# A change to a kernel

A Trainium2 kernel in Tile. Each change is traced through the code before it is run; then its result is given, and at the end why.

## The inputs

From the reference program:

~~~python
D_MODEL = 1024
BATCH = 1
SEQ = 256
DEPTH = 2
N_MIXERS = 2
N_A_LAYERS = (DEPTH + 1) // 2
N_B_LAYERS = DEPTH // 2
D_FF = ((8 * D_MODEL // 3 + 127) // 128) * 128
CHUNK = 128
A_DIM = 2 * D_MODEL
A_HEADS = 8
A_HEAD_DIM = A_DIM // A_HEADS
POOL_WINDOWS = (2, 4, 8, 16)
B_GROUPS = len(POOL_WINDOWS)
B_DIM = D_MODEL
B_GROUP_DIM = B_DIM // B_GROUPS
EPS = 1e-6
kernel_name = "hybrid_sgu_pool_macaron"
_first_inputs = setup_inputs
_narrow_inputs = setup_inputs
_drawn_inputs = setup_inputs
def setup_inputs(seed: int = 0) -> dict:
    key = jax.random.key(seed)
    ks = jax.random.split(key, 16)
    f32 = jnp.float32
    nrm = lambda k, shape, fan_in: jax.random.normal(k, shape, f32) * (fan_in ** -0.5)
    gain = lambda k, shape: 1.0 + 0.02 * jax.random.normal(k, shape, f32)
    return {
        "x": jax.random.normal(ks[0], (BATCH, SEQ, D_MODEL), f32),
        "ffn_norm": gain(ks[1], (DEPTH, 2, D_MODEL)),
        "ffn_w_in": nrm(ks[2], (DEPTH, 2, D_MODEL, 2 * D_FF), D_MODEL),
        "ffn_w_out": nrm(ks[3], (DEPTH, 2, D_FF, D_MODEL), D_FF),
        "mix_norm": gain(ks[4], (DEPTH, D_MODEL)),
        "a_w_in": nrm(ks[5], (N_A_LAYERS, D_MODEL, 2 * A_DIM), D_MODEL),
        "a_v_norm": gain(ks[6], (N_A_LAYERS, A_DIM)),
        "a_w_s": nrm(ks[7], (N_A_LAYERS, A_HEADS, CHUNK, CHUNK), CHUNK),
        "a_b_s": 1.0 + 0.02 * jax.random.normal(ks[8], (N_A_LAYERS, A_HEADS, CHUNK), f32),
        "a_w_out": nrm(ks[9], (N_A_LAYERS, A_DIM, D_MODEL), A_DIM),
        "b_w_in": nrm(ks[10], (N_B_LAYERS, D_MODEL, B_DIM), D_MODEL),
        "b_w_grp": nrm(ks[11], (N_B_LAYERS, B_GROUPS, B_GROUP_DIM, B_GROUP_DIM), B_GROUP_DIM),
        "b_scale": gain(ks[12], (N_B_LAYERS, B_DIM)),
        "b_w_out": nrm(ks[13], (N_B_LAYERS, B_DIM, D_MODEL), B_DIM),
        "final_norm": gain(ks[14], (D_MODEL,)),
    }
def setup_inputs(seed=0):
    import zlib
    import numpy as np
    out = dict(_first_inputs(seed))
    spreads = {}
    factors = {'ffn_norm': 3.848,
     'mix_norm': 3.021,
     'a_v_norm': 7.393,
     'a_b_s': 5.636,
     'b_scale': 5.43,
     'final_norm': 2.873}
    for name, (base, spread) in spreads.items():
        noise = np.random.default_rng([zlib.crc32(name.encode()), seed]).standard_normal(out[name].shape)
        drawn = base * np.exp(spread * noise) if base else spread * noise
        out[name] = __import__('jax').numpy.asarray(drawn.astype(out[name].dtype))
    for name, factor in factors.items():
        out[name] = (out[name] * factor).astype(out[name].dtype)
    return out
def setup_inputs(seed=0):
    out = dict(_narrow_inputs(seed))
    wider = {'a_v_norm': 4.45, 'a_b_s': 4.11, 'b_scale': 5.43, 'final_norm': 3.24}
    for name, times in wider.items():
        mean = out[name].mean()
        out[name] = (mean + times * (out[name] - mean)).astype(out[name].dtype)
    return out
def setup_inputs(seed=0):
    import zlib
    import numpy as np
    out = dict(_drawn_inputs(seed))
    spreads = {}
    factors = {}
    for name, (base, spread) in spreads.items():
        noise = np.random.default_rng([zlib.crc32(name.encode()), seed]).standard_normal(out[name].shape)
        drawn = base * np.exp(spread * noise) if base else spread * noise
        out[name] = __import__('jax').numpy.asarray(drawn.astype(out[name].dtype))
    for name, factor in factors.items():
        out[name] = (out[name] * factor).astype(out[name].dtype)
    return out
~~~

## The kernel

This version passes the check below.

~~~python
import math
from contextlib import ExitStack
import numpy as np
import concourse.bass as bass
import concourse.tile as tile
from concourse import mybir
from concourse.masks import make_identity
from concourse._compat import with_exitstack
F32 = mybir.dt.float32
F32R = mybir.dt.float32r
AF = mybir.ActivationFunctionType
ALU = mybir.AluOpType
P = 128
D = 1024
S = 256
FF = 2816
DEPTH = 2
EPS = 1e-6
NT = S // P
KD = D // P
A_DIM = 2 * D
HEADS = 8
HD = A_DIM // HEADS
WINDOWS = (2, 4, 8, 16)
NG = len(WINDOWS)
GD = D // NG
NCH = FF // 256
NA = 2 * A_DIM // 512
FFN_R = (0.5, None)
GELU_C = math.sqrt(2.0 / math.pi)
MIX_R = ((math.sqrt(0.044715), GELU_C, 0.5), ())
RAW_BUFS = 4
W_BUFS = 8
LAG = 4
LAG_MIX = 2
LAG_END = 2
PACE = 3
LOW = 2
HOP = 3
GATE = 10
T2K = 8
BATCH = 2
TURN = 6
TURN_MIX = 3
WAY = 14
LEFT, RIGHT = (tuple((t, h) for t in range(NT)) for h in range(2))
@with_exitstack
def trunk_kernel(
    ctx: ExitStack,
    tc: tile.TileContext,
    x_in: bass.AP,
    ffn_norm0: bass.AP,
    ffn_norm: bass.AP,
    ffn_w_in: bass.AP,
    ffn_w_out: bass.AP,
    mix_norm: bass.AP,
    a_w_in: bass.AP,
    a_v_norm: bass.AP,
    a_ws: bass.AP,
    a_bs: bass.AP,
    a_w_out: bass.AP,
    b_w_in: bass.AP,
    b_w_grp: bass.AP,
    b_scale: bass.AP,
    b_w_out: bass.AP,
    final_norm: bass.AP,
    band: bass.AP,
    inv_cnt: bass.AP,
    out: bass.AP,
):
    nc = tc.nc
    V, A, G, PE = nc.vector, nc.scalar, nc.gpsimd, nc.tensor
    const = ctx.enter_context(tc.tile_pool(name="const", bufs=1))
    rawp = ctx.enter_context(tc.tile_pool(name="rawp", bufs=RAW_BUFS))
    wp = ctx.enter_context(tc.tile_pool(name="wp", bufs=W_BUFS))
    hp = ctx.enter_context(tc.tile_pool(name="hp", bufs=1))
    gp = ctx.enter_context(tc.tile_pool(name="gp", bufs=24))
    sq = ctx.enter_context(tc.tile_pool(name="sq", bufs=2))
    hbm = ctx.enter_context(tc.tile_pool(name="hbm", bufs=2, space=bass.MemoryType.DRAM))
    tmp = ctx.enter_context(tc.tile_pool(name="tmp", bufs=2))
    tiny = ctx.enter_context(tc.tile_pool(name="tiny", bufs=4))
    pm = ctx.enter_context(tc.tile_pool(name="pm", bufs=6, space=bass.MemoryType.PSUM))
    pt = ctx.enter_context(tc.tile_pool(name="pt", bufs=2, space=bass.MemoryType.PSUM))
    x = [const.tile([P, D], F32, name=f"x{t}") for t in range(NT)]
    ident = const.tile([P, P], F32, name="ident")
    neg_half = const.tile([P, 1], F32, name="neg_half")
    gcol = const.tile([P, KD], F32, name="gcol")
    fl = "p k t -> p (k t)"
    def f32(ap):
        return ap.bitcast(F32)
    def t2k(name):
        return tmp.tile([P, 512], F32, name=name, tag="t2k", bufs=T2K)
    def g_tile(name, cols=None):
        return gp.tile(cols or [P, 2, S], F32R, name=name, tag="g2k")
    pending = []
    state = {"in": False, "cool": 0, "hush": 0, "loaded": 0, "half": 0, "piece": 0, "taken": 0, "free": 0}
    def later(n, fn):
        pending.append([n, fn])
    def tick(flush=False):
        if state["in"]:
            return
        state["in"] = True
        for p in pending:
            p[0] -= 1
        state["cool"] -= 1
        state["hush"] -= 1
        while True:
            due = [p for p in pending if flush or p[0] <= 0]
            if not due:
                break
            pending.remove(due[0])
            due[0][1]()
        pump()
        state["in"] = False
    def mm3(acc, ah, al, bh, bl, start, stop):
        PE.matmul(acc, lhsT=ah, rhs=bh, start=start, stop=False)
        PE.matmul(acc, lhsT=ah, rhs=bl, start=False, stop=False)
        PE.matmul(acc, lhsT=al, rhs=bh, start=False, stop=stop)
        tick()
    halves = []
    def by_unit(units):
        halves.extend(u[:, e * 1024:(e + 1) * 1024] for u in units for e in range(2))
    def by_pair(chunks):
        by_unit([c[u] for u in range(2) for c in chunks[:2]])
        by_unit([u for c in chunks[2:] for u in c])
    def by_column(units, lag):
        cut = len(units) - lag
        by_unit(units[:cut])
        halves.extend(u[:, e * 1024:(e + 1) * 1024] for e in range(2) for u in units[cut:])
    for i in range(DEPTH):
        j = i // 2
        (by_pair if i else lambda cs: by_unit(sum(cs, [])))([[ffn_w_in[2 * i, c, u] for u in range(2)] for c in range(NCH)])
        by_column([ffn_w_out[2 * i, u] for u in range(NCH)], LAG)
        if i % 2 == 0:
            by_pair([[a_w_in[j, c, u] for u in range(2)] for c in range(NA)])
            by_column([a_w_out[j, u] for u in range(A_DIM // 256)], LAG_MIX)
        else:
            by_unit([b_w_in[j, 0, u] for u in range(2)] + [b_w_grp[j]])
            by_unit([b_w_in[j, 1, u] for u in range(2)])
            by_column([b_w_out[j, u] for u in range(4)], LAG_MIX)
        by_pair([[ffn_w_in[2 * i + 1, c, u] for u in range(2)] for c in range(NCH)])
        by_column([ffn_w_out[2 * i + 1, u] for u in range(NCH)], LAG if i + 1 < DEPTH else LAG_END)
    raws, ws_ = {}, {}
    n_halves = len(halves)
    def fetch(parts=1):
        n = state["loaded"]
        if n == n_halves:
            return
        state["loaded"] += 1
        raws[n] = rawp.tile([P, 1024], F32, name="raw", tag="raw")
        w = 1024 // parts
        for e in range(parts):
            nc.sync.dma_start(raws[n][:, e * w:(e + 1) * w], halves[n][:, e * w:(e + 1) * w])
    def pieces(n):
        return 2 if n < 4 else 1
    def split_piece(now=False):
        n, q = state["half"], state["piece"]
        if q == 0:
            ws_[n] = tuple(wp.tile([P, 1024], F32R, name=f"w{e}", tag=f"w{e}") for e in ("hi", "lo"))
        hi, lo = ws_[n]
        raw = raws[n]
        w = 1024 // pieces(n)
        c = slice(q * w, (q + 1) * w)
        A.copy(hi[:, c], raw[:, c])
        last = q + 1 == pieces(n)
        state["half"], state["piece"] = (n + 1, 0) if last else (n, q + 1)
        def low():
            V.tensor_tensor(lo[:, c], raw[:, c], f32(hi[:, c]), op=ALU.subtract)
            if last:
                fetch()
        lows.append((n, low))
        later(LOW, lambda: run_low(low))
        if now:
            run_low(low)
    lows = []
    def run_low(low):
        while any(f is low for _, f in lows):
            lows.pop(0)[1]()
    def ahead():
        return state["half"] < min(n_halves, state["free"] + W_BUFS)
    def pump():
        if state["cool"] <= 0 and state["hush"] <= 0 and ahead():
            split_piece()
            state["cool"] = PACE if state["half"] - state["taken"] > 2 else PACE - 1
    def take(whole=True):
        n = state["taken"]
        state["taken"] += 1
        while whole and state["half"] <= n:
            assert state["half"] < state["free"] + W_BUFS
            split_piece()
        while whole and lows and lows[0][0] <= n:
            lows.pop(0)[1]()
        return ws_[n]
    def release():
        def f():
            state["free"] += 1
        later(1, f)
    def load_gain(src):
        g = tmp.tile([P, D], F32, name="gain", tag="gain")
        nc.sync.dma_start(g, src.partition_broadcast(P))
        return g
    def rsqrt(ms, tag):
        o = tiny.tile([P, 1], F32, name=tag, tag=tag, bufs=2)
        G.tensor_tensor(o, ms, neg_half, op=ALU.pow)
        return o
    def scaled(a, b, name):
        o = tiny.tile([P, 1], F32, name=name, tag="scaled", bufs=12)
        V.tensor_scalar(o, a, b, None, op0=ALU.mult)
        return o
    def split(ps, hi, lo, gap=1):
        A.copy(hi, ps)
        low = lambda: V.tensor_tensor(lo, ps, f32(hi), op=ALU.subtract)
        if gap:
            later(gap, low)
        else:
            low()
    def square(t, c):
        sq = t2k("sq")
        a = tiny.tile([P, 1], F32, name="ssq", bufs=6)
        A.activation(sq[:, :c.stop - c.start], x[t][:, c], AF.Square, scale=1.0 / 32.0, accum_out=a)
        return a
    def rstd(t, parts):
        ms = tiny.tile([P, 1], F32, name="ms")
        V.tensor_scalar(ms, parts[0], parts[1], EPS, op0=ALU.add, op1=ALU.add)
        return rsqrt(ms, f"rstd{t}")
    def norm_T(gain, factors, across=(), back=TURN):
        hT = [[None, None, None, []] for _ in range(NT)]
        ssq = {0: [], 1: []}
        def tiles(t, h):
            if h == 0:
                for e, n in enumerate(("hh", "hl")):
                    hT[t][e] = hp.tile([P, KD * P], F32R, name=f"{n}{t}", tag=f"{n}{t}")
            return hT[t][:2]
        def stat(t, h):
            ssq[t].append(square(t, slice(h * 512, (h + 1) * 512)))
            if h == 1:
                later(1, lambda: rows(t))
        def rows(t):
            r = hT[t][2] = rstd(t, ssq[t])
            later(1, lambda: hT[t][3].extend(scaled(r, r if f is None else f, f"r{t}") for f in factors))
        def first(t, h):
            ps = pt.tile([P, 4, P], F32, name="tp", tag="tp")
            for e in range(4):
                k = 4 * h + e
                PE.transpose(ps[:, e, :], x[t][:, k * P:(k + 1) * P], ident)
            c = slice(h * 512, (h + 1) * 512)
            hh, hl = tiles(t, h)
            xs = t2k("xs")
            g = gcol[:, 4 * h:4 * h + 4].unsqueeze(2).to_broadcast([P, 4, P])
            V.tensor_tensor(xs.rearrange("p (k t) -> p k t", k=4), ps, g, op=ALU.mult)
            def fin():
                A.copy(hh[:, c], xs)
                V.tensor_tensor(hl[:, c], xs, f32(hh[:, c]), op=ALU.subtract)
            return fin
        def half(t, h):
            c = slice(h * 512, (h + 1) * 512)
            xs = t2k("xs")
            V.tensor_tensor(xs, x[t][:, c], gain[0][:, c], op=ALU.mult)
            state["hush"] = 4
            def turn():
                ps = pt.tile([P, 512], F32, name="tp", tag="tp")
                for k in range(4):
                    PE.transpose(ps[:, k * P:(k + 1) * P], xs[:, k * P:(k + 1) * P], ident)
                hh, hl = tiles(t, h)
                split(ps, hh[:, c], hl[:, c])
                later(2, lambda: stat(t, h))
            def move():
                z = sq.tile([P, 4, 4, 32], F32, name="gq", tag="gq")
                V.transpose(z.rearrange("p q k i -> p k q i"), xs.rearrange("p (k q j) -> p k q j", k=4, q=4))
                e = sq.tile([P, 4, 4, 32], F32, name="ge", tag="ge")
                quadrants(z.rearrange("p q k i -> p q (k i)"), [e[32 * q:32 * q + 32].rearrange("p a k i -> p a (k i)") for q in range(4)], P, back)
                later(WAY, lambda: take_in(e))
            def take_in(e):
                hh, hl = (o[:, c].rearrange("p (k a i) -> p a k i", k=4, a=4) for o in tiles(t, h))
                A.copy(hh, e)
                later(1, lambda: V.tensor_tensor(hl, e, f32(hh), op=ALU.subtract))
            if (t, h) in across:
                later(1, move)
                later(2, lambda: stat(t, h))
            else:
                later(4, turn)
        return half, first, stat, hT
    def proj_in(chunks, hT, use, start):
        whole = state["taken"] > 0
        order = [(c, t, 4 * h) for h in range(2) for t in range(NT) for c in range(start)]
        order += [(c, t, 4 * h) for c in range(start, chunks) for t in range(NT) for h in range(2)]
        w, pss = {}, {}
        for c, t, k0 in order:
            if (c, t) not in pss:
                pss[c, t] = pm.tile([P, 512], F32, name="mm", tag="mm")
            for k in range(k0, k0 + 4):
                if (c, k // 2) not in w:
                    w[c, k // 2] = take(whole or c > 0)
                wh, wl = w[c, k // 2]
                cs = slice((k % 2) * 512, (k % 2 + 1) * 512)
                mm3(pss[c, t], hT[t][0][:, k * P:(k + 1) * P], hT[t][1][:, k * P:(k + 1) * P], wh[:, cs], wl[:, cs], k == 0, k == KD - 1)
                if t == NT - 1 and k % 2 == 1:
                    release()
            if k0:
                use(c, t, pss[c, t])
    def proj_out(n, lhs, scale, half, lag, tail=False):
        acc = [[pm.tile([P, 512], F32, name="mm", tag="mm") for _ in range(2)] for _ in range(NT)]
        left, right = slice(0, 512), slice(512, 1024)
        w = {}
        def part(u, t, c, a, u0, u1):
            e = c.start // 512
            if (u, e) not in w:
                w[u, e] = take()
            for j in range(2):
                k = 2 * u + j
                hi, lo = (o[:, j * 512 + c.start % 512:][:, :c.stop - c.start] for o in w[u, e])
                mm3(a, *lhs(k, t), hi, lo, k == 2 * u0, k == 2 * u1 - 1)
            if t == NT - 1 and c.stop % 512 == 0:
                release()
        def add(t, c, a):
            V.scalar_tensor_tensor(x[t][:, c], a, scale(t), x[t][:, c], op0=ALU.mult, op1=ALU.add)
        cut = n - lag
        split_sum = (NT - 1, 1) if tail else None
        for u in range(cut):
            for t in range(NT):
                for e, c in enumerate((left, right)):
                    part(u, t, c, acc[t][e], 0, cut if (t, e) == split_sum else n)
        if tail:
            later(2, lambda: add(NT - 1, right, acc[-1][1]))
            order = [(t, c, acc[t][e], 0) for t in range(NT) for e, c in enumerate((left, right))][:-1]
            for c in (slice(512, 768), slice(768, 1024)):
                order.append((NT - 1, c, pm.tile([P, 512], F32, name="mm", tag="mm")[:, 0:256], cut))
        else:
            order = [(t, c, acc[t][e], 0) for e, c in enumerate((left, right)) for t in range(NT)]
        for t, c, a, u0 in order:
            for u in range(cut, n):
                part(u, t, c, a, u0, n)
            add(t, c, a)
            half(t, c.start // 512)
    def quadrants(squares, to, n, turn):
        d = hbm.tile([P, 4, n], F32, name="dq", tag="dq")
        nc.sync.dma_start(d, squares)
        src = d.rearrange("(a j) q n -> q j a n", a=4)
        def back():
            for q in range(4):
                nc.sync.dma_start(to[q], src[q])
        later(turn, back)
    def turned(n, out, trip, closing=False):
        squares = {}
        def put(c, t, src):
            b, m = c // BATCH, min(BATCH, n - c // BATCH * BATCH)
            if b not in squares:
                squares[b] = sq.tile([P, 4, m, 2, NT, 32], F32, name="gq", tag="gq")
            V.transpose(
                squares[b][:, :, c % BATCH, :, t, :].rearrange("p q k i -> p k q i"),
                src.rearrange("p (k q j) -> p k q j", k=2, q=4),
            )
            if t == NT - 1 and c % BATCH == m - 1:
                later(2, lambda: move(b, m))
        def move(b, m):
            e = sq.tile([P, 4, m, 2, NT, 32], F32, name="ge", tag="ge")
            to = "p c k t i -> p (c k t i)"
            for q in range(4):
                for a in range(4):
                    (G if a % 2 else nc.sync).dma_start(e[32 * q:32 * q + 32, a].rearrange(to), squares[b][32 * a:32 * a + 32, q].rearrange(to))
            if closing and b == (n - 1) // BATCH:
                G.drain()
            for c in range(m):
                later(trip + 3 * c, lambda c=c: take_in(b * BATCH + c, e[:, :, c]))
        def take_in(c, e):
            hi, lo = g_tile("gh"), g_tile("gl")
            src = e.rearrange("p a k t i -> p a (k t) i")
            to = "p k (t a i) -> p a (k t) i"
            h, l = (x.rearrange(to, t=NT, a=4) for x in (hi, lo))
            A.copy(h, src)
            later(1, lambda: V.tensor_tensor(l, src, f32(h), op=ALU.subtract))
            out[c] = hi, lo
        return put
    def ffn(i, hT, half, start, tail=False):
        gT, rh, r2 = {}, {}, {}
        put = turned(NCH, gT, 32, closing=tail)
        def use(c, t, ps):
            if c == 0:
                rh[t], r2[t] = hT[t][3]
            th = tmp.tile([P, 256], F32, name="th", tag="c1k", bufs=2)
            A.activation(th, ps[:, 0:256], AF.Tanh, scale=rh[t])
            def mul():
                s = tmp.tile([P, 256], F32, name="s", tag="c1k", bufs=2)
                V.scalar_tensor_tensor(s, th, 1.0, ps[:, 0:256], op0=ALU.add, op1=ALU.mult)
                g = tmp.tile([P, 256], F32, name="g", tag="g1k", bufs=4)
                V.scalar_tensor_tensor(g, s, r2[t], ps[:, 256:512], op0=ALU.mult, op1=ALU.mult)
                later(1, lambda: put(c, t, g))
            later(1, mul)
        proj_in(NCH, hT, use, start)
        def lhs(k, t):
            hi, lo = gT[k // 2]
            return hi[:, k % 2, t * P:(t + 1) * P], lo[:, k % 2, t * P:(t + 1) * P]
        proj_out(NCH, lhs, lambda t: 0.25, half, LAG_END if tail else LAG, tail)
    def prep_a(j):
        vn = load_gain(a_v_norm[j, 0:D])
        wm = tmp.tile([P, HEADS, P], F32, name="wm", tag="wm", bufs=1)
        nc.sync.dma_start(wm, a_ws[j])
        bs = tiny.tile([P, HEADS], F32, name="bs", bufs=1)
        nc.sync.dma_start(bs, a_bs[j])
        G.affine_select(
            out=wm, in_=wm, compare_op=ALU.is_ge, fill=0.0, base=0,
            pattern=[[0, HEADS], [1, P]], channel_multiplier=-1,
        )
        return [vn], wm, bs
    def mixer_a(j, hT, half, prep, next_gain):
        vn_g, wm, bs = prep
        vn_g.append(load_gain(a_v_norm[j, D:2 * D]))
        r, vs, ssq, yT, ws, k_sq, k_th, half_r, rv = {}, {}, {0: [], 1: []}, {}, {}, {}, {}, {}, {}
        def gelu2(ps, t, o, after=None):
            a = t2k("ga")
            A.activation(a, ps, AF.Square, scale=k_sq[t])
            def s1():
                V.scalar_tensor_tensor(a, a, 1.0, ps, op0=ALU.add, op1=ALU.mult)
                later(HOP, s2)
            def s2():
                A.activation(o, a, AF.Tanh, scale=k_th[t])
                later(HOP, s3)
            def s3():
                V.scalar_tensor_tensor(o, o, 1.0, ps, op0=ALU.add, op1=ALU.mult)
                if after:
                    later(HOP, lambda: after(a))
            later(HOP, s1)
        def v_scale(t):
            ms = ssq[t][0]
            for q in ssq[t][1:]:
                s2 = tiny.tile([P, 1], F32, name="ssum")
                V.tensor_tensor(s2, ms, q, op=ALU.add)
                ms = s2
            hr2 = tiny.tile([P, 1], F32, name="hr2")
            V.tensor_scalar(hr2, r[t], r[t], 0.5, op0=ALU.mult, op1=ALU.mult)
            m = tiny.tile([P, 1], F32, name="msv")
            V.tensor_scalar(m, ms, hr2, EPS, op0=ALU.mult, op1=ALU.add)
            q = rsqrt(m, "rv")
            def fin():
                rv[t] = tiny.tile([P, 1], F32, name=f"rvr{t}", bufs=1)
                V.tensor_scalar(rv[t], q, r[t], 0.5, op0=ALU.mult, op1=ALU.mult)
                later(0, lambda: gate_weights(t, 0))
            later(1, fin)
        def gate_weights(t, q):
            wsh, wsl = g_tile("wsh", [P, 4, P]), g_tile("wsl", [P, 4, P])
            A.activation(wsh, wm[:, 4 * q:4 * q + 4, :], AF.Copy, scale=rv[t])
            for e in range(4):
                ws[t, 4 * q + e] = wsh[:, e, :], wsl[:, e, :]
            def low():
                V.scalar_tensor_tensor(wsl, wm[:, 4 * q:4 * q + 4, :], rv[t], f32(wsh), op0=ALU.mult, op1=ALU.subtract)
            later(1, low)
        def use(c, t, ps):
            if c == 0:
                r[t] = hT[t][2]
                k_sq[t], k_th[t], half_r[t] = hT[t][3]
            if c < 4:
                v = t2k("v")
                def after(sq):
                    a = tiny.tile([P, 1], F32, name="ssv", bufs=8)
                    A.activation(sq, v, AF.Square, scale=1.0 / 64.0, accum_out=a)
                    ssq[t].append(a)
                    vg = t2k("vg")
                    G.tensor_tensor(vg, v, vn_g[c // 2][:, (c % 2) * 512:(c % 2 + 1) * 512], op=ALU.mult)
                    vh, vl = g_tile("vh", [P, 512]), g_tile("vl", [P, 512])
                    later(HOP, lambda: split(vg, vh, vl, HOP))
                    vs[c, t] = vh, vl
                    if c == 3:
                        later(1, lambda: v_scale(t))
                gelu2(ps, t, v, after)
                return
            q = c - 4
            u = us[q, t] = t2k("u")
            gelu2(ps, t, u)
            if t == 0 and q == 1:
                for t_ in range(NT):
                    later(6 + t_, lambda t_=t_: gate_weights(t_, 1))
                later(8, next_gain)
            if t == NT - 1:
                for t_ in range(NT):
                    later(GATE + t_, lambda t_=t_: gate(q, t_))
        us = {}
        put = turned(HEADS, yT, 24)
        def gate(q, t):
            vh, vl = vs[q, t]
            pg = pt.tile([P, 512], F32, name="tp", tag="tp")
            for e in range(2):
                cs = slice(e * HD, (e + 1) * HD)
                mm3(pg[:, cs], *ws[t, 2 * q + e], vh[:, cs], vl[:, cs], True, True)
            def mul():
                for e in range(2):
                    hd = 2 * q + e
                    cs = slice(e * HD, (e + 1) * HD)
                    y = tmp.tile([P, HD], F32, name="y", tag="g1k", bufs=4)
                    V.scalar_tensor_tensor(y, pg[:, cs], bs[:, hd:hd + 1], us[q, t][:, cs], op0=ALU.add, op1=ALU.mult)
                    later(1 + e, lambda hd=hd, y=y: put(hd, t, y))
            later(3, mul)
        proj_in(NA, hT, use, 2)
        def lhs(k, t):
            hi, lo = yT[k // 2]
            return hi[:, k % 2, t * P:(t + 1) * P], lo[:, k % 2, t * P:(t + 1) * P]
        proj_out(A_DIM // 256, lhs, lambda t: half_r[t], half, LAG_MIX)
    def prep_b(j):
        braw = tmp.tile([P, NG, 384], F32, name="braw", tag="wm", bufs=1)
        nc.sync.dma_start(braw, band)
        sc = tiny.tile([P, KD], F32, name="sc", bufs=1)
        nc.sync.dma_start(sc, b_scale[j])
        return braw, sc
    def mixer_b(j, hT, half, prep, next_gain):
        braw, sc = prep
        ic = tmp.tile([P, NG, S], F32, name="gain", tag="gain")
        nc.sync.dma_start(ic.rearrange("p g t -> p (g t)"), inv_cnt.partition_broadcast(P))
        later(3, next_gain)
        bm = []
        def bands():
            for g in range(NG):
                b = g_tile("bm", [P, 384])
                A.copy(b, braw[:, g, :])
                bm.append(b)
        later(10, bands)
        ph, plo = {}, {}
        def use(c, t, ps):
            h, l = g_tile("ph", [P, 512]), g_tile("pl", [P, 512])
            r = hT[t][2]
            A.activation(h, ps, AF.Copy, scale=r)
            ph[c, t], plo[c, t] = h, l
            later(1, lambda: V.scalar_tensor_tensor(l, ps, r, f32(h), op0=ALU.mult, op1=ALU.subtract))
            if t == NT - 1:
                for e in range(2):
                    later(3 + e, lambda g=2 * c + e: pools(g))
                    later(8 + 2 * e, lambda g=2 * c + e: group(g))
            if c == 0 and t == NT - 1:
                grp.extend(take() for _ in range(2))
        pool, yT, grp = {}, {}, []
        def pools(g):
            ps = pt.tile([P, 2, S], F32, name="tp", tag="tp")
            for m in range(2):
                c, cs = g // 2, slice((g % 2) * 256 + m * P, (g % 2) * 256 + (m + 1) * P)
                PE.matmul(ps[:, m, :], lhsT=ph[c, 0][:, cs], rhs=bm[g][:, 0:S], start=True, stop=False)
                PE.matmul(ps[:, m, :], lhsT=plo[c, 0][:, cs], rhs=bm[g][:, 0:S], start=False, stop=False)
                PE.matmul(ps[:, m, P:S], lhsT=ph[c, 1][:, cs], rhs=bm[g][:, S:S + P], start=False, stop=False)
                PE.matmul(ps[:, m, P:S], lhsT=plo[c, 1][:, cs], rhs=bm[g][:, S:S + P], start=False, stop=True)
            pf = t2k("pf").rearrange("p (k t) -> p k t", k=2)
            for m in range(2):
                V.tensor_tensor(pf[:, m, :], ps[:, m, :], ic[:, g, :], op=ALU.mult)
            h, l = g_tile("qh"), g_tile("ql")
            later(1, lambda: split(pf.rearrange(fl), h.rearrange(fl), l.rearrange(fl)))
            pool[g] = h, l
        def group(g):
            gh, gl = grp[g // 2]
            ps = pt.tile([P, 2, S], F32, name="tp", tag="tp")
            for m in range(2):
                for k in range(2):
                    base = g % 2 * 512 + k * 256 + m * P
                    w_h, w_l = gh[:, base:base + P], gl[:, base:base + P]
                    mm3(ps[:, m, :], w_h, w_l, pool[g][0][:, k, :], pool[g][1][:, k, :], k == 0, k == 1)
            h, l = g_tile("gh"), g_tile("gl")
            for m in range(2):
                s_ = sc[:, 2 * g + m:2 * g + m + 1]
                A.activation(h[:, m, :], ps[:, m, :], AF.Copy, scale=s_)
            def low():
                for m in range(2):
                    s_ = sc[:, 2 * g + m:2 * g + m + 1]
                    V.scalar_tensor_tensor(l[:, m, :], ps[:, m, :], s_, f32(h[:, m, :]), op0=ALU.mult, op1=ALU.subtract)
            later(1, low)
            yT[g] = h, l
            if g % 2 == 1:
                release()
        def lhs(k, t):
            hi, lo = yT[k // 2]
            return hi[:, k % 2, t * P:(t + 1) * P], lo[:, k % 2, t * P:(t + 1) * P]
        proj_in(2, hT, use, 0)
        proj_out(4, lhs, lambda t: 1.0, half, LAG_MIX)
    def final_norm_of(gain):
        xl, xr, ssq = {}, {}, {0: [], 1: []}
        def half(t, h):
            n = len(ssq[t])
            last = t == NT - 1
            c = [slice(0, 512), slice(512, 768) if last else slice(512, 1024), slice(768, 1024)][n]
            done = c.stop == D
            ssq[t].append(square(t, c))
            if n < 2:
                (xr if n else xl)[t] = t2k("xs")
            to = xr[t][:, c.start - 512:c.stop - 512] if n else xl[t]
            V.tensor_tensor(to, x[t][:, c], gain[0][:, c], op=ALU.mult)
            if not done:
                if n == 1:
                    e = tiny.tile([P, 1], F32, name="sse")
                    V.tensor_tensor(e, ssq[t][0], ssq[t][1], op=ALU.add)
                    ssq[t][0] = e
                return
            r = rstd(t, [ssq[t][0], ssq[t][n]])
            ol, or_ = t2k("o"), t2k("o")
            V.tensor_scalar(ol, xl[t], r, None, op0=ALU.mult)
            nc.sync.dma_start(out[t * P:(t + 1) * P, 0:512], ol)
            A.activation(or_[:, 0:320], xr[t][:, 0:320], AF.Copy, scale=r)
            V.tensor_scalar(or_[:, 320:512], xr[t][:, 320:512], r, None, op0=ALU.mult)
            nc.scalar.dma_start(out[t * P:(t + 1) * P, 512:1024], or_)
        return half
    E = mybir.EngineType
    with tc.manual_schedule(engines={E.PE, E.Activation, E.DVE, E.Pool, E.SP}):
        def load_x(t, h):
            c = slice(h * 512, (h + 1) * 512)
            nc.sync.dma_start(x[t][:, c], x_in[t * P:(t + 1) * P, c])
        nc.scalar.dma_start(gcol, ffn_norm0)
        load_x(0, 0)
        load_x(0, 1)
        fetch(2)
        load_x(1, 0)
        fetch(2)
        fetch()
        load_x(1, 1)
        fetch()
        warm = tmp.tile([P, 512], mybir.dt.bfloat16, name="warm", tag="t2k", bufs=T2K)
        V.memset(warm, 0.0)
        wps = pm.tile([P, 512], F32, name="mm", tag="mm")
        def keep_warm(n):
            for _ in range(n):
                PE.matmul(wps, lhsT=warm[:, 0:P], rhs=warm, start=True, stop=True)
        make_identity(nc, ident)
        G.memset(neg_half, -0.5)
        table = tiny.tile([P, 1], F32, name="table")
        A.activation(table, neg_half, AF.Tanh)
        keep_warm(6)
        _, first, stat, hT = norm_T(None, FFN_R)
        f0 = first(0, 0)
        f1 = first(0, 1)
        f0()
        for _ in range(2):
            split_piece(True)
        keep_warm(6)
        state["hush"] = 8
        def second():
            f = first(1, 0)
            for _ in range(2):
                split_piece(True)
            f()
            f1()
        def third():
            for _ in range(2):
                split_piece(True)
            f = first(1, 1)
            for _ in range(2):
                split_piece(True)
            f()
        later(1, second)
        later(4, third)
        later(7, lambda: [stat(0, h) for h in range(2)])
        later(9, lambda: [stat(1, h) for h in range(2)])
        def gain_of(src):
            g = []
            return g, lambda: g.append(load_gain(src))
        prep = []
        for i in range(DEPTH):
            g, get = gain_of(mix_norm[i])
            half, _, _, nxt = norm_T(g, MIX_R[i % 2], LEFT + (RIGHT if i % 2 == 0 else ()))
            later(120, get)
            later(150, lambda: prep.append((prep_a if i % 2 == 0 else prep_b)(i // 2)))
            ffn(2 * i, hT, half, 2 if i else 1)
            hT = nxt
            g, get = gain_of(ffn_norm[i, 1])
            half, _, _, nxt = norm_T(g, FFN_R, RIGHT, TURN_MIX)
            (mixer_a if i % 2 == 0 else mixer_b)(i // 2, hT, half, prep[i], get)
            hT = nxt
            g, get = gain_of(ffn_norm[i + 1, 0] if i + 1 < DEPTH else final_norm)
            later(120, get)
            if i + 1 < DEPTH:
                half, _, _, nxt = norm_T(g, FFN_R, LEFT + RIGHT)
            else:
                half, nxt = final_norm_of(g), None
            ffn(2 * i + 1, hT, half, 2, tail=i + 1 == DEPTH)
            hT = nxt
        tick(flush=True)
def _band():
    m = np.zeros((P, NG, 384), np.float32)
    inv = np.zeros((NG, S), np.float32)
    t = np.arange(S)
    for g, w in enumerate(WINDOWS):
        cnt = np.minimum(t + 1, w)
        inv[g] = (1.0 / cnt).astype(np.float32)
        s = np.arange(S)[:, None]
        full = ((s <= t[None]) & (s > t[None] - w)).astype(np.float32)
        full -= np.diag(cnt).astype(np.float32)
        m[:, g, :S] = full[:P]
        m[:, g, S:] = full[P:, P:]
    return m, inv.reshape(-1)
def _layout(inputs):
    a = {k: np.asarray(v) for k, v in inputs.items()}
    o = {}
    o["x"] = a["x"].reshape(S, D)
    o["ffn_norm0"] = a["ffn_norm"][0, 0].reshape(KD, P).T
    o["ffn_norm"] = a["ffn_norm"]
    w = a["ffn_w_in"].reshape(2 * DEPTH, 2, 4, P, 2, NCH, 256)
    o["ffn_w_in"] = w.transpose(0, 5, 1, 3, 2, 4, 6).reshape(2 * DEPTH, NCH, 2, P, 2048)
    def rows(w, n):
        k = w.shape[-2] // 256
        return w.reshape(n, k, 2, P, 2, 512).transpose(0, 1, 3, 4, 2, 5).reshape(n, k, P, 2048)
    def cols(w):
        n, c = w.shape[0], w.shape[-1] // 512
        return w.reshape(n, 2, 4, P, c, 512).transpose(0, 4, 1, 3, 2, 5).reshape(n, c, 2, P, 2048)
    o["ffn_w_out"] = rows(a["ffn_w_out"], 2 * DEPTH)
    o["mix_norm"] = a["mix_norm"]
    w = a["a_w_in"]
    o["a_w_in"] = cols(np.concatenate([w[..., A_DIM:], w[..., :A_DIM]], axis=-1))
    o["a_v_norm"] = a["a_v_norm"]
    o["a_w_s"] = a["a_w_s"].transpose(0, 3, 1, 2)
    o["a_b_s"] = a["a_b_s"].transpose(0, 2, 1)
    o["a_w_out"] = rows(a["a_w_out"], a["a_w_out"].shape[0])
    o["b_w_in"] = cols(a["b_w_in"])
    n = a["b_w_grp"].shape[0]
    o["b_w_grp"] = a["b_w_grp"].reshape(n, NG, 2, P, GD).transpose(0, 3, 1, 2, 4).reshape(n, P, 2048)
    o["b_scale"] = a["b_scale"].reshape(n, KD, P).transpose(0, 2, 1)
    o["b_w_out"] = rows(a["b_w_out"], n)
    o["final_norm"] = a["final_norm"]
    o["band"], o["inv_cnt"] = _band()
    return {k: np.ascontiguousarray(v) for k, v in o.items()}
def kernel(**inputs):
    import concourse.bacc as _bacc
    from concourse.bass_utils import run_bass_kernel_spmd as _run
    nc = _bacc.Bacc("TRN2", target_bir_lowering=False, num_devices=1)
    arrays, args = {}, []
    for name, a in _layout(inputs).items():
        arrays[f"in_{name}"] = a
        args.append(nc.dram_tensor(f"in_{name}", a.shape, mybir.dt.from_np(a.dtype), kind="ExternalInput").ap())
    args.append(nc.dram_tensor("out_0", (S, D), F32, kind="ExternalOutput").ap())
    with tile.TileContext(nc) as tc:
        trunk_kernel(tc, *args)
    r = _run(nc, [arrays], core_ids=[0])
    return r.results[0]["out_0"].reshape(1, S, D)
~~~

## The check

Each version is built for the chip and then run in the instruction-level simulator with its race detector on. The run must end, and the outputs must be finite and agree with the reference within bounds. A version can fail by a data race, a semaphore race, a deadlock, NaN or inf, wrong values, a read of memory that it has not written, or a refusal by the build. The simulator fills memory that was never written with NaN and refuses most reads of bytes that still belong to an earlier tile. Tile gives a tile its slot at its first write; tiles of one tag take their slots in the order in which the code first writes them, while other ready work may be reordered; a deadlock over slots is found when the kernel is built. The race detector takes semaphore waits and drains, with what follows from them, as order. Queue order serves between TensorE's matmuls and transposes, except in the row-tile case below; on another engine it does not order a compute instruction's write after an earlier compute instruction's read, whatever the distance. It also counts as data races, when nothing orders them, two engines on one PSUM bank and 32-partition quadrant, reads included; two matmuls from different row tiles of one tiling mode into one bank and quadrant; and two Pool instructions in which different Q7 cores both read or both write the same 16 partitions, the cores being counted from each operand's start partition. A wait on an engine's compute instruction covers its earlier compute instructions. Most reads of SBUF or PSUM bytes last written under another tensor's name are refused, padding included.

## Change 1, to the kernel above

~~~diff
--- before.py
+++ after.py
@@ -30,6 +30,7 @@
 GELU_C = math.sqrt(2.0 / math.pi)
 MIX_R = ((math.sqrt(0.044715), GELU_C, 0.5), ())
 RAW_BUFS = 4
+WARM = 12
 W_BUFS = 8
 LAG = 4
 LAG_MIX = 2
@@ -49,6 +50,7 @@
     ctx: ExitStack,
     tc: tile.TileContext,
     x_in: bass.AP,
+    x_cols: bass.AP,
     ffn_norm0: bass.AP,
     ffn_norm: bass.AP,
     ffn_w_in: bass.AP,
@@ -225,12 +227,15 @@
         return rsqrt(ms, f"rstd{t}")
     def norm_T(gain, factors, across=(), back=TURN):
         hT = [[None, None, None, []] for _ in range(NT)]
+        wide = {}
         ssq = {0: [], 1: []}
+        def new_tiles(t):
+            return [hp.tile([P, KD * P], F32R, name=f"{n}{t}", tag=f"{n}{t}") for n in ("hh", "hl")]
         def tiles(t, h):
             if h == 0:
-                for e, n in enumerate(("hh", "hl")):
-                    hT[t][e] = hp.tile([P, KD * P], F32R, name=f"{n}{t}", tag=f"{n}{t}")
-            return hT[t][:2]
+                wide[t] = new_tiles(t)
+                hT[t][:2] = [[o[:, k * P:(k + 1) * P] for k in range(KD)] for o in wide[t]]
+            return wide[t]
         def stat(t, h):
             ssq[t].append(square(t, slice(h * 512, (h + 1) * 512)))
             if h == 1:
@@ -238,20 +243,18 @@
         def rows(t):
             r = hT[t][2] = rstd(t, ssq[t])
             later(1, lambda: hT[t][3].extend(scaled(r, r if f is None else f, f"r{t}") for f in factors))
-        def first(t, h):
-            ps = pt.tile([P, 4, P], F32, name="tp", tag="tp")
-            for e in range(4):
-                k = 4 * h + e
-                PE.transpose(ps[:, e, :], x[t][:, k * P:(k + 1) * P], ident)
-            c = slice(h * 512, (h + 1) * 512)
-            hh, hl = tiles(t, h)
-            xs = t2k("xs")
-            g = gcol[:, 4 * h:4 * h + 4].unsqueeze(2).to_broadcast([P, 4, P])
-            V.tensor_tensor(xs.rearrange("p (k t) -> p k t", k=4), ps, g, op=ALU.mult)
-            def fin():
-                A.copy(hh[:, c], xs)
-                V.tensor_tensor(hl[:, c], xs, f32(hh[:, c]), op=ALU.subtract)
-            return fin
+        def first(k, xk):
+            if k % 4 == 0:
+                wide[k // 4] = new_tiles(k // 4)
+            hi, lo = (o[:, k % 4 * S:(k % 4 + 1) * S] for o in wide[k // 4])
+            g = gcol[:, k:k + 1]
+            A.activation(hi, xk, AF.Copy, scale=g)
+            V.scalar_tensor_tensor(lo, xk, g, f32(hi), op0=ALU.mult, op1=ALU.subtract)
+            for t in range(NT):
+                for e, o in enumerate((hi, lo)):
+                    if k == 0:
+                        hT[t][e] = []
+                    hT[t][e].append(o[:, t * P:(t + 1) * P])
         def half(t, h):
             c = slice(h * 512, (h + 1) * 512)
             xs = t2k("xs")
@@ -280,20 +283,36 @@
             else:
                 later(4, turn)
         return half, first, stat, hT
-    def proj_in(chunks, hT, use, start):
-        whole = state["taken"] > 0
-        order = [(c, t, 4 * h) for h in range(2) for t in range(NT) for c in range(start)]
-        order += [(c, t, 4 * h) for c in range(start, chunks) for t in range(NT) for h in range(2)]
+    def head_chunk(hT, use):
+        ps = [pm.tile([P, 512], F32, name="mm", tag="mm") for _ in range(NT)]
+        for k in range(KD):
+            if k % 2 == 0:
+                wh, wl = take(False)
+            cs = slice((k % 2) * 512, (k % 2 + 1) * 512)
+            for t in range(NT):
+                PE.matmul(ps[t], lhsT=hT[t][0][k], rhs=wh[:, cs], start=k == 0, stop=False)
+                PE.matmul(ps[t], lhsT=hT[t][1][k], rhs=wh[:, cs], start=False, stop=False)
+            tick()
+            for t in range(NT):
+                PE.matmul(ps[t], lhsT=hT[t][0][k], rhs=wl[:, cs], start=False, stop=k == KD - 1)
+            tick()
+            if k % 2 == 1:
+                release()
+        for t in range(NT):
+            later(6 + t, lambda t=t: use(0, t, ps[t]))
+    def proj_in(chunks, hT, use, start, c0=0):
+        order = [(c, t, 4 * h) for h in range(2) for t in range(NT) for c in range(c0, start)]
+        order += [(c, t, 4 * h) for c in range(max(c0, start), chunks) for t in range(NT) for h in range(2)]
         w, pss = {}, {}
         for c, t, k0 in order:
             if (c, t) not in pss:
                 pss[c, t] = pm.tile([P, 512], F32, name="mm", tag="mm")
             for k in range(k0, k0 + 4):
                 if (c, k // 2) not in w:
-                    w[c, k // 2] = take(whole or c > 0)
+                    w[c, k // 2] = take()
                 wh, wl = w[c, k // 2]
                 cs = slice((k % 2) * 512, (k % 2 + 1) * 512)
-                mm3(pss[c, t], hT[t][0][:, k * P:(k + 1) * P], hT[t][1][:, k * P:(k + 1) * P], wh[:, cs], wl[:, cs], k == 0, k == KD - 1)
+                mm3(pss[c, t], hT[t][0][k], hT[t][1][k], wh[:, cs], wl[:, cs], k == 0, k == KD - 1)
                 if t == NT - 1 and k % 2 == 1:
                     release()
             if k0:
@@ -386,7 +405,9 @@
                 V.scalar_tensor_tensor(g, s, r2[t], ps[:, 256:512], op0=ALU.mult, op1=ALU.mult)
                 later(1, lambda: put(c, t, g))
             later(1, mul)
-        proj_in(NCH, hT, use, start)
+        if not start:
+            head_chunk(hT, use)
+        proj_in(NCH, hT, use, start, 0 if start else 1)
         def lhs(k, t):
             hi, lo = gT[k // 2]
             return hi[:, k % 2, t * P:(t + 1) * P], lo[:, k % 2, t * P:(t + 1) * P]
@@ -593,19 +614,26 @@
         return half
     E = mybir.EngineType
     with tc.manual_schedule(engines={E.PE, E.Activation, E.DVE, E.Pool, E.SP}):
-        def load_x(t, h):
-            c = slice(h * 512, (h + 1) * 512)
-            nc.sync.dma_start(x[t][:, c], x_in[t * P:(t + 1) * P, c])
+        def load_x(t):
+            nc.sync.dma_start(x[t], x_in[t * P:(t + 1) * P, :])
         nc.scalar.dma_start(gcol, ffn_norm0)
-        load_x(0, 0)
-        load_x(0, 1)
+        xT = [t2k("xT") for _ in range(KD // 2)]
+        def load_xT(k0, k1):
+            o = xT[k0 // 2][:, k0 % 2 * S:k0 % 2 * S + (k1 - k0) * S]
+            nc.sync.dma_start(o, x_cols[:, k0 * S:k1 * S])
+        raws[0] = rawp.tile([P, 1024], F32, name="raw", tag="raw")
+        state["loaded"] = 1
+        for e in range(2):
+            c = slice(e * 512, (e + 1) * 512)
+            load_xT(e, e + 1)
+            nc.sync.dma_start(raws[0][:, c], halves[0][:, c])
+        load_xT(2, 4)
         fetch(2)
-        load_x(1, 0)
-        fetch(2)
+        load_xT(4, 6)
         fetch()
-        load_x(1, 1)
+        load_xT(6, 8)
         fetch()
-        warm = tmp.tile([P, 512], mybir.dt.bfloat16, name="warm", tag="t2k", bufs=T2K)
+        warm = tmp.tile([P, 512], mybir.dt.bfloat16, name="warm", tag="c1k", bufs=2)
         V.memset(warm, 0.0)
         wps = pm.tile([P, 512], F32, name="mm", tag="mm")
         def keep_warm(n):
@@ -615,32 +643,16 @@
         G.memset(neg_half, -0.5)
         table = tiny.tile([P, 1], F32, name="table")
         A.activation(table, neg_half, AF.Tanh)
-        keep_warm(6)
+        keep_warm(WARM)
         _, first, stat, hT = norm_T(None, FFN_R)
-        f0 = first(0, 0)
-        f1 = first(0, 1)
-        f0()
-        for _ in range(2):
+        for k in range(KD):
+            first(k, xT[k // 2][:, k % 2 * S:(k % 2 + 1) * S])
             split_piece(True)
-        keep_warm(6)
-        state["hush"] = 8
-        def second():
-            f = first(1, 0)
-            for _ in range(2):
-                split_piece(True)
-            f()
-            f1()
-        def third():
-            for _ in range(2):
-                split_piece(True)
-            f = first(1, 1)
-            for _ in range(2):
-                split_piece(True)
-            f()
-        later(1, second)
-        later(4, third)
-        later(7, lambda: [stat(0, h) for h in range(2)])
-        later(9, lambda: [stat(1, h) for h in range(2)])
+            if k in (1, 3):
+                load_x(k // 2)
+        state["hush"] = 6
+        for t in range(NT):
+            later(14 + 2 * t, lambda t=t: [stat(t, h) for h in range(2)])
         def gain_of(src):
             g = []
             return g, lambda: g.append(load_gain(src))
@@ -650,7 +662,7 @@
             half, _, _, nxt = norm_T(g, MIX_R[i % 2], LEFT + (RIGHT if i % 2 == 0 else ()))
             later(120, get)
             later(150, lambda: prep.append((prep_a if i % 2 == 0 else prep_b)(i // 2)))
-            ffn(2 * i, hT, half, 2 if i else 1)
+            ffn(2 * i, hT, half, 2 if i else 0)
             hT = nxt
             g, get = gain_of(ffn_norm[i, 1])
             half, _, _, nxt = norm_T(g, FFN_R, RIGHT, TURN_MIX)
@@ -682,6 +694,7 @@
     a = {k: np.asarray(v) for k, v in inputs.items()}
     o = {}
     o["x"] = a["x"].reshape(S, D)
+    o["x_cols"] = o["x"].T.reshape(KD, P, S).transpose(1, 0, 2).reshape(P, KD * S)
     o["ffn_norm0"] = a["ffn_norm"][0, 0].reshape(KD, P).T
     o["ffn_norm"] = a["ffn_norm"]
     w = a["ffn_w_in"].reshape(2 * DEPTH, 2, 4, P, 2, NCH, 256)
~~~

### Trace

1. The hunks in order.
 - `WARM = 12` is a new constant, and `x_cols` is a new second DRAM argument.
 - `norm_T` gains `wide` and `new_tiles`. `hT[t][0]` and `hT[t][1]` become lists of KD column slices. Pool `hp` tags hh0, hl0, hh1 and hl1 stay at one slot each.
 - `first(k, xk)` drops the PE transposes and takes an already transposed block, using one ScalarE and one VectorE instruction.
 - `head_chunk` is new: two `pm` banks, 48 matmuls, 16 ticks, then two delayed `use` calls. `proj_in` gains `c0` and loses `whole`.
 - `ffn` calls `head_chunk` when `start` is 0.
 - The prologue has four `t2k` tiles `xT`, a manual `raws[0]`, later loads of `x`, `warm` moved to tag `c1k` with `bufs=2`, and `keep_warm(WARM)`. The `first`/`split_piece` loop replaces `second` and `third`, and `stat` moves to ticks 14 and 16.
 - `_layout` adds `x_cols`.

2. Does the argument list line up? `_layout` inserts `x`, `x_cols`, `ffn_norm0`, and the signature reads `x_in, x_cols, ffn_norm0`. `o["x"].T.reshape(KD, P, S).transpose(1, 0, 2)` puts feature k*128+p at row p, columns k*256 to k*256+255. `load_xT(1, 2)` writes xT[0][:, 256:512] from columns 256:512, and `load_xT(6, 8)` writes xT[3][:, 0:512] from 1536:2048. These match.

3. Are the `hT` lists right? For k=0, `wide[0]` is made, `hi` is columns 0:256, and each t appends its 128 columns. k=3 gives 768:1024 of hh0, k=4 starts hh1, and k=7 ends it. Each list has eight entries. Later norms fill `hT[t][:2]` from `wide[t]` at h=0. In the LEFT-only norm with lag 4, `take_in` for (0,0) comes at +15 ticks, while the turn of (0,1) comes at +16+4. `wide[0]` therefore exists. For t=1 the numbers are +23 and +28. This closes.

4. Are the operands of `first` legal? ScalarE takes a [P,1] scale, as the Trainium skill's ScalarE page allows ("immediates or `[128,1]` per-partition pointer operands"). VectorE computes x*g minus hi from SBUF operands starting at partition 0. Both are written before the head matmuls read them.

5. The weights. `raws[0]` is set by hand with `loaded` = 1, and three fetches bring it to 4. Eight calls `split_piece(True)` cover halves 0 to 3 at two pieces each. Each second piece runs `low()` and then `fetch()`, so `loaded` ends at 8. The SP queue at k=1 waits for the copy and subtraction of half 0, whose bytes were loaded by DMAs issued earlier. No cycle arises there. `take(False)` returns halves 0, 1, 2 and 3 with both parts written. The pump resumes at tick 6 with half 4, so `take()` at c=1 finds it split. The four releases match the four takes.

6. Head accumulation: `ps[t]` opens with `start=k == 0` on the first matmul only and closes on the `wl` matmul of k=7. Each `ps[t]` is a full bank. The products hi·wh, lo·wh and hi·wl are all present. With `wps`, two head banks and the c=1 pair, five of six `pm` slots are in use, so this closes.

7. Are the row factors ready? `stat(0)` is at tick 14, `rows(0)` at 15 and the factors at 16. For t=1 these are 16, 17 and 18. After the 16 head ticks, `later(6 + t, ...)` makes `use(0, 0)` due at tick 22 and `use(0, 1)` at 23. Unpacking `hT[t][3]` finds two entries. `use(1, 0)` comes right after tick 24, with `rh[0]` set.

8. Tag `c1k` has `bufs=2`. Its tiles are now `warm`, then `th` and `s` of each `use`. In `use`, `A.activation(th, ...)` is emitted at once and `later(1, mul)` delays `s`. Can two `th` be written before the first `s`?
 - At the end of `head_chunk`, `pending` receives [6, use(0,0)] and [7, use(0,1)], in that order.
 - Tick 22: use(0,0) runs, emits th(0,0) and appends [1, mul(0,0)] at the end of the list.
 - Tick 23: all counts drop, so use(0,1) and mul(0,0) are both at 0. `due` keeps list order and `due[0]` is taken. use(0,1) was appended at tick 16, so it precedes mul(0,0).
 - use(0,1) therefore emits th(0,1) first, and only then does mul(0,0) emit s(0,0).
 The order of first writes in the tag is warm, th(0,0), th(0,1), s(0,0).

9. The slots for that order: warm has slot 0 and th(0,0) slot 1. th(0,1) takes slot 0 once the warm matmuls finish. s(0,0) needs a third place. th(0,0) can be released only after its reader, `V.scalar_tensor_tensor(s, th, 1.0, ps[:, 0:256], ...)`, which is the very instruction that writes s(0,0). th(0,1) is released only by the write of s(0,1), which comes later. s(0,0) thus waits for itself or for a successor. Reordering does not help, since tiles of one tag are first written in code order and the block is scheduled manually.

10. Did the earlier version meet this? There, `use` calls were at least four ticks apart: with `start` 1, (0,0) and (0,1) are separated by `for k in range(k0, k0 + 4)`. `mul` ran one tick after each `th`, so the order was th, s, th, s, and two slots sufficed. The one-tick spacing `6 + t` is what breaks it. Could another tick fall between? Ticks advance by one per `mm3`, and both counts are relative to the same tick 16, so the tie at 23 is exact.

11. Remaining places. `t2k` holds four `xT` and then four `sq`, eight slots, and `xT` is read before `sq` is needed. At `put`, squares 0 would be filled at ticks 24, 25, 26 and 34, with the move after the last. `mixer_b` calls `proj_in(2, hT, use, 0)` with `c0` = 0, so its order is unchanged. `x[t]` is loaded whole before `square` and `add` read it. Nothing further appears.

12. Weighing: data layout, numerics and accumulation close. The slot cycle on `c1k` at the first `s` tile holds on every schedule and would be met while the kernel is being built, before any simulation. The forecast is a deadlock over slots: s(0,0) needs a slot held by th(0,0) and th(0,1).

Verdict before the run: it deadlocks (chance of passing: 4 in 100).

### Result

The version deadlocked.

~~~text
DeadlockException: Deadlock detected!
Tile s_330 (needed by I-331, InstTensorScalarPtr from kernel.py::403) is waiting for a slot of tag 'c1k' of pool 'tmp' (bufs=2); all of that tag's slots are held by th_320, th_325.
Tile raw_361 (needed by I-362, InstDMACopy from kernel.py::155) is waiting for a slot of tag 'raw' (without tag= or offset=, a tile's tag is its name) of pool 'rawp' (bufs=4); all of that tag's slots are held by raw_256, raw_286, raw_309, raw_328.
If the tiles on a line above must be live at the same time, raise bufs= for their tag or give some of them another tag.
  line 733, in kernel: with tile.TileContext(nc) as tc:
~~~

## Trying a fix

Steps 8 and 9 found it: s_330 is s(0,0), and th_320 and th_325 are th(0,0) and th(0,1), holding both slots of c1k. The raw_361 line likely follows from it, VectorE being stuck. One repair is to place each s before the next th; merely writing 6 + 2 * t would let use(1,0) in after tick 24.

~~~diff
--- before.py
+++ after.py
@@ -300,5 +300,5 @@
                 release()
         for t in range(NT):
-            later(6 + t, lambda t=t: use(0, t, ps[t]))
+            later(5 + 2 * t, lambda t=t: use(0, t, ps[t]))
     def proj_in(chunks, hT, use, start, c0=0):
         order = [(c, t, 4 * h) for h in range(2) for t in range(NT) for c in range(c0, start)]
~~~

The uses now fall at ticks 21 and 23, their mul calls at 22 and 24, and use(1,0) follows tick 24. Tag c1k is written th, s, th, s, th, each slot free by an earlier instruction. The row factors are ready at 16 and 18. The six pm banks and the four g1k slots still suffice. The remaining risk is a race or slot fault in the new prologue that the deadlock hid. Chance of passing: 88 in 100.

The patched version passed the check.

The pass confirms that spacing the two `use` calls two ticks apart clears both waits of the message, and no fault showed behind them; the patched version was not run on a chip. The patch cures the fault for the check by reordering first writes. It keeps every part of the change: the first call moves from tick 22 to 21, the second stays at 23. No other printed place needs mending.

## Why change 1 failed

The deciding rule is the check's: tiles of one tag are first written in the order in which the code writes them, so a third tile cannot wait for a slot that only its own write, or a later one, would free. Before the change, at least four `mm3` ticks between `use` calls, with `mul` one tick after each, protected the same lines.

On a chip. The build stops while the instructions are being ordered, so no program exists and nothing reaches a chip.

The trace in hindsight. Steps 8 and 9 decided it, and the run bears them out. Recounted: 16 head ticks, `use` at 22 and 23, factors complete at 16 and 18, `put` at 24, 25, 26 and 34, `loaded` at 8. Step 10 named the right protection, four ticks between calls. The raw line went unforecast. The patched version's pass supports the layout, `hT` lists and head accumulation closed in steps 2, 3 and 6, since those lines stay. It ran the `stat` ticks 14 and 16 of step 7 too; its `use` calls fall at 21 and 23, still after the factors, and its `put` calls at 23, 25, 26 and 34.

To carry over. When a change moves callbacks that each emit one tile now and its consumer at a later tick, replay the pending list in order, with the calls made directly between ticks, and write down the tag's first writes against its `bufs`. Entries due on the same tick run in the order in which they were appended.
